# A change to a kernel

A Trainium2 kernel in raw Bass. Each change is traced through the code before it is run; then its result is given, and at the end why.

## The inputs

From the reference program:

~~~python
D_MODEL = 1024
BATCH = 1
SEQ = 256
DEPTH = 2
N_MEM = 256
D_FF = 2816
EPS = 1e-6
GLA_HEADS = 4
GLA_DK = D_MODEL // 2 // GLA_HEADS
GLA_DV = D_MODEL // GLA_HEADS
GLA_GATE_RANK = 16
GLA_GATE_TAU = 16.0
GLA_CHUNK = 64
MLA_HEADS = 8
MLA_Q_RANK = 384
MLA_KV_RANK = 256
MLA_NOPE = 128
MLA_ROPE = 64
MLA_DV = 128
ROPE_BASE = 10000.0
Q_BLOCK = 128
MEM_HEADS = 4
MEM_DH = 128
MEM_Q_WIDTH = MEM_HEADS * MEM_DH
MIX_WIDTH = D_MODEL + MEM_Q_WIDTH
GLA_WIDTHS = (GLA_HEADS * GLA_DK, GLA_HEADS * GLA_DK, GLA_HEADS * GLA_DV,
              GLA_GATE_RANK, GLA_HEADS * GLA_DV, MEM_Q_WIDTH)
GLA_IN = sum(GLA_WIDTHS)
GLA_SPLITS = tuple(int(c) for c in np.cumsum(GLA_WIDTHS)[:-1])
MLA_WIDTHS = (MLA_Q_RANK, MLA_KV_RANK, MLA_ROPE, MEM_Q_WIDTH)
MLA_IN = sum(MLA_WIDTHS)
MLA_SPLITS = tuple(int(c) for c in np.cumsum(MLA_WIDTHS)[:-1])
N_GLA = (DEPTH + 1) // 2
N_MLA = DEPTH // 2
DEPTH_2 = 1
D_MIX = D_MODEL
D_LRU = D_MIX // 2
LRU_HEADS = 8
CONV_WIDTH = 4
LRU_C = 8.0
def setup_inputs(seed=0):
    out = dict(first_inputs(seed))
    for name, value in second_inputs(seed + 1).items():
        if name != "x":
            out[name + "_2"] = value
    return out
def setup_inputs(seed=0):
    import zlib
    import numpy as np
    out = dict(_drawn_inputs(seed))
    spreads = {}
    factors = {'ffn1_norm': 3.083,
     'ffn2_norm': 3.936,
     'mem_norm': 7.709,
     'memq_norm': 8.0,
     'memk_norm': 8.0,
     'gla_out_norm': 4.093,
     'mla_q_norm': 8.0,
     'mla_kv_norm': 8.0,
     'mla_qn_norm': 8.0,
     'mla_qr_norm': 8.0,
     'mla_kn_norm': 8.0,
     'mla_kr_norm': 8.0,
     'norm1_g_2': 4.01,
     'conv_b_2': 3.542,
     'lru_ba_f_2': 29.041,
     'lru_bx_f_2': 27.014,
     'lru_ba_b_2': 33.028,
     'lru_bx_b_2': 21.443,
     'norm2_g_2': 4.974,
     'normf_g_2': 22.856}
    for name, (base, spread) in spreads.items():
        noise = np.random.default_rng([zlib.crc32(name.encode()), seed]).standard_normal(out[name].shape)
        drawn = base * np.exp(spread * noise) if base else spread * noise
        out[name] = __import__('jax').numpy.asarray(drawn.astype(out[name].dtype))
    for name, factor in factors.items():
        out[name] = (out[name] * factor).astype(out[name].dtype)
    return out
~~~

## The kernel

This version passes the check below. Parts that the changes do not touch are left out, as marked.

~~~python
from contextlib import ExitStack
import concourse.bass as bass
from concourse import mybir
import numpy as np
ALU = mybir.AluOpType
ACT = mybir.ActivationFunctionType
AX = mybir.AxisListType
F32 = mybir.dt.float32
F32R = mybir.dt.float32r
BF16 = mybir.dt.bfloat16
I32 = mybir.dt.int32
P = 128
D = 1024
KD = D // P
T = 256
# ... lines 16 to 22 stand in the diff
N_EVEN, N_ODD = (NCH + 1) // 2, NCH // 2
NFFN = 4
GH, GDK, GDV, GRANK, GC = 4, 128, 256, 16, 64
TAU = 16.0
MH, NOPE, ROPE, MDV = 8, 128, 64, 128
# ... lines 28 to 32 left out
CT = DL // P
CONV = 4
LRU_C = 8.0
NE, CAP, FE = 16, 32, 2048
# ... lines 37 to 41 left out
VROW = {}
def _pack(names):
    at = 0
    for name, n in names:
        VROW[name] = at
        at += n
    return at
NVA = _pack([("ffn1", 16), ("ffn2", 16), ("mix", 16), ("mem", 16), ("norm1", 8), ("norm2", 8), ("gla_b", 4),
             ("memq", 2), ("memk", 2), ("mlaq", 3), ("mlakv", 2), ("qn", 1), ("kn", 1), ("kr", 1), ("qr", 1),
             ("conv_w", 16), ("conv_b", 4)])
NVB = _pack([("ba_f", 4), ("ba_b", 4), ("bx_f", 4), ("bx_b", 4), ("lam_f", 4), ("lam_b", 4)])
C_ID, C_ONES, C_BLK, C_ROT, C_CAUSAL, C_GMASK, C_IOTA, C_PIDX, C_EPS, C_MEAN = 0, 128, 256, 384, 512, 640, 768, 800, 801, 802
NCONST = 930
NFOUR = 256 + 2 * T + 2 * T
def constants():
    c = np.zeros((P, NCONST), np.float32)
    i = np.arange(P)
    c[:, C_ID:C_ID + P] = np.eye(P)
    c[:, C_ONES:C_ONES + P] = 1.0
    c[:, C_BLK:C_BLK + P] = (i[:, None] // ROPE) == (i[None, :] // ROPE)
    rot = np.zeros((P, P), np.float32)
    h = ROPE // 2
    for m in range(P):
        if m % ROPE < h:
            rot[m + h, m] = -1.0
        else:
            rot[m - h, m] = 1.0
    c[:, C_ROT:C_ROT + P] = rot
    c[:, C_CAUSAL:C_CAUSAL + P] = np.where(i[None, :] <= i[:, None], 0.0, NEG)
    c[:, C_GMASK:C_GMASK + P] = (i[:, None] // GC == i[None, :] // GC) & (i[:, None] <= i[None, :])
    c[:, C_IOTA:C_IOTA + CAP] = 1.0 + np.arange(CAP)
    c[:, C_PIDX] = 1.0 + i % CAP
    c[:, C_EPS] = EPS
    c[:, C_MEAN:C_MEAN + P] = 1.0 / D
    return c
def rope_constants():
    inv = (np.float32(1.0) / (np.float32(10000.0) ** (np.arange(0, ROPE, 2, dtype=np.float32) / np.float32(ROPE))))
    ang = np.arange(T, dtype=np.float32)[:, None] * inv[None, :].astype(np.float32)
    cos, sin = np.cos(ang).T, np.sin(ang).T
    return np.concatenate([np.tile(cos, (4, 1)), np.tile(sin, (4, 1))], axis=1).astype(np.float32)
def fourier_constants():
    n = np.arange(P)
    wd = 2 * np.pi * ((n[:, None] * n[None, :]) % P) / P
    s = np.arange(T)
    ws = 2 * np.pi * ((s[:, None] * s[None, :]) % T) / T
    scale = 1.0 / np.sqrt(T * P)
    cs = np.cos(ws).reshape(TT, P, T).transpose(1, 0, 2).reshape(P, TT * T)
    ss = -np.sin(ws).reshape(TT, P, T).transpose(1, 0, 2).reshape(P, TT * T)
    return np.concatenate([np.cos(wd) * scale, np.sin(wd) * scale, cs, ss], axis=1).astype(np.float32)
def program(nc, A, out):
    ctx = ExitStack()
    with ctx:
        def sem(name):
            return ctx.enter_context(nc.semaphore(name))
        def place(name, n):
            at = -(-nc.sbuf_base // 32) * 32
            return ctx.enter_context(nc.sbuf_tensor(name, [P, n], F32)), at
# ... lines 99 to 104 left out
        top = [0]
# ... lines 106 to 110 left out
        xT = words(KD * T).rearrange("p (k t) -> p k t", k=KD)
        xn = words(TT * D).rearrange("p (t d) -> p t d", t=TT)
        xnT = words(KD * T).rearrange("p (k t) -> p k t", k=KD)
# ... lines 114 to 116 left out
        memhat = words(KD * T).rearrange("p (k t) -> p k t", k=KD)
        memT = words(KD * T).rearrange("p (k t) -> p k t", k=KD)
        cst = words(NCONST)
        ident, ones = cst[:, C_ID:C_ID + P], cst[:, C_ONES:C_ONES + P]
# ... lines 121 to 123 left out
        iota, pidx, epsc = cst[:, C_IOTA:C_IOTA + CAP], cst[:, C_PIDX:C_PIDX + 1], cst[:, C_EPS:C_EPS + 1]
        vec = words(NVA + NVB)
        lam8 = words(8)
        small = words(256)
        rrow = words(T)
        x = xnT.rearrange("p k t -> p (k t)").rearrange("p (t d) -> p t d", t=TT)
        sq = xn.rearrange("p t d -> p (t d)")
# ... lines 131 to 134 left out
        def hi(ap):
            n = 1
            for d in ap.shape[1:]:
                n *= d
            at = (bulk_at if ap.tensor.name == bulk.name else keep_at) + 4 * ap.offset
            key = (at, n)
            if key not in rounded:
                rounded[key] = nc.alloc_sbuf_tensor_at(f"part{at}", [P, n], F32R, offset=at)
            return bass.AP(rounded[key], 0, [[n, P]] + [list(d) for d in ap.ap[1:]])
# ... lines 144 to 146 left out
        def vcol(name, i=0):
            base = VROW[name] + (NVA if name in ("ba_f", "bx_f", "lam_f", "ba_b", "bx_b", "lam_b") else 0)
            return vec[:, base + i:base + i + 1]
        ps = ctx.enter_context(nc.psum_tensor("ps", [P, 8, HALF], F32))
        def bank(b):
            return ps[:, b, :]
        ybank = ps[:, 4:8, :].rearrange("p (t h) n -> p t h n", t=TT)
        def yT(k):
            return ps[:, 4 + k // 2, (k % 2) * T:(k % 2 + 1) * T]
        def slot(s):
            return wall[:, s * SLOT:(s + 1) * SLOT]
# ... lines 158 to 167 stand in the diff
        rope_loaded = sem("rope_loaded")
        four_loaded = sem("four_loaded")
# ... lines 170 to 172 left out
        gu_ready = [sem("gu_ready0"), sem("gu_ready1")]
# ... lines 174 to 176 left out
        gu_hi = sem("gu_hi")
        dn_hi = sem("dn_hi")
        gu_split = sem("gu_split")
# ... lines 180 to 187 left out
        x_ready = sem("x_ready")
# ... lines 189 to 203 left out
        nsq_done = sem("nsq_done")
# ... lines 205 to 209 left out
        x_turned = sem("x_turned")
        rwg_done = sem("rwg_done")
        gel_done = sem("gel_done")
        xnT_act = sem("xnT_act")
        xnT_dve = sem("xnT_dve")
# ... lines 215 to 221 stand in the diff
        lam_exp = sem("lam_exp")
        lam_done = sem("lam_done")
# ... lines 224 to 272 left out
        def plan(name, bnk, eng):
            count[eng] += 1
            where[name] = (len(order), bnk, eng, count[eng])
            order.append(name)
        def done(name):
            return where[name][0] + 1
        def out_of(name):
            _, _, eng, n = where[name]
            return (act_out if eng == "act" else dve_out), n
        def tbank(name):
            return bank(where[name][1])
# ... lines 284 to 292 left out
        def plan_heads(tag, n):
            for i in range(n + 3):
                if i < n:
                    plan(f"{tag}.sc{i}", (0, 1, 6)[i % 3], "act")
                if 2 <= i < n + 2:
# ... lines 298 to 305 stand in the diff
        g = 0
        for nm in [f"q{h}" for h in range(GH)] + [f"k{h}" for h in range(GH)] + ["al"] + [f"la{h}" for h in range(GH)]:
# ... lines 308 to 399 left out
        for L in range(2):
# ... lines 401 to 434 left out
        for key in mix_slots:
# ... lines 436 to 454 left out
        for n, key in enumerate(mix_slots):
# ... lines 456 to 470 left out
        def flat(ap):
            return ap.rearrange("p a b -> p (a b)")
# ... lines 473 to 476 left out
        PAR = (0, 0, 1, 1)
        def w_hi(f, b, i):
            return view((9232, 0)[1 - b if f == 3 else b] + i * SLOT, SLOT)
# ... lines 480 to 493 left out
        alow_w = view(17664, KD * GRANK).rearrange("p (k c) -> p k c", k=KD)
# ... lines 495 to 516 left out
        four = v3(11296, CT, T)
# ... lines 518 to 536 left out
        onesT = view(E0 + 10272, T)
        rw = flat(memT)[:, 0:KD * NE].rearrange("p (k e) -> p k e", k=KD)
# ... lines 539 to 545 stand in the diff
            if isinstance(c, int) and c < 2 and f != 2:
                if f:
                    eng.wait_ge(used, NCH * f)
            else:
                eng.wait_ge(used, NCH * f + c - 1)
        def filled(f, c, b):
            before = sum(N_EVEN if PAR[g] == b else N_ODD for g in range(f))
# ... lines 553 to 559 stand in the diff
        @block.sync
# ... lines 561 to 588 stand in the diff
                ffn_chunk(f, NCH - 1, p)
            def mix_loads(n0, n1):
                for n in range(n0, n1):
# ... lines 592 to 596 left out
                    if what.startswith("memkv"):
                        dst, src = s.rearrange("p (k n) -> p k n", k=KD), w8(A["mem_w_kv"][int(what[-1])], i * CW, CW)
                    elif what == "gla":
                        dst, src = s.rearrange("p (k n) -> p k n", k=KD), w8(A["gla_w_in"][0], i, CW)
                    elif what == "mla":
                        dst, src = s.rearrange("p (k n) -> p k n", k=KD)[:, :, 0:i[1]], w8(A["mla_w_in"][0], i[0], i[1])
                        if i[1] < CW:
                            sp.dma_start(s.rearrange("p (k n) -> p k n", k=KD)[:, :, i[1]:CW],
                                         w8(A["mla_w_in"][0], i[0] + P, ROPE)).then_inc(mix_ready[n % MIX_SLOTS], 16)
                    elif what == "uq":
# ... lines 607 to 613 left out
                        dst, c, width = parts[-1]
                        src = w8(A["mla_w_uq"][0], i * 384 + c, width)
                    elif what == "ukv":
                        dst = s.rearrange("p (k n) -> p k n", k=2)
                        src = w8(A["mla_w_ukv"][0], i * D, D)
                    elif what == "win2":
                        dst, src = s.rearrange("p (k n) -> p k n", k=KD), w8(A["w_in_2"], i * CW, CW)
                    elif what == "wout2":
                        dst = s.rearrange("p (j n) -> p j n", j=2)
                        src = A["w_out_2"].rearrange("(c j p) n -> c p j n", p=P, j=2)[i]
                    else:
                        dst = s.rearrange("p (j n) -> p j n", j=2)
                        src = A["w_out"][int(what[-1])].rearrange("(c j p) n -> c p j n", p=P, j=2)[i]
                    sp.dma_start(dst, src).then_inc(mix_ready[n % MIX_SLOTS], 16)
            def expert_loads(e, first):
                for i in range(12):
                    b = i % 6
                    if not first or i >= 6:
                        sp.wait_ge(moe_used, 12 * e + i - 5)
# ... lines 633 to 638 left out
                    dst = wide(b)
                    if first and i < 6:
                        if i == 2:
                            sp.wait_ge(tile_done, done("fo3"))
# ... lines 643 to 653 stand in the diff
            sp.dma_start(rope_t, A["rope"]).then_inc(rope_loaded, 16)
            mix_loads(NGLA, NMLA)
            ffn_loads(3)
            mix_loads(NMLA, len(mix_slots))
            sp.wait_ge(dn_used, NFFN * NCH)
# ... lines 659 to 661 left out
            for t in range(TT):
                sp.wait_ge(out_done, t + 1)
                sp.dma_start(out[0][t * P:(t + 1) * P, :], xn[:, t, :]).then_inc(stored, 16)
            sp.wait_ge(stored, 16 * TT)
        GAINS = [("ffn1", 0), ("mix", 0), ("ffn2", 0), ("ffn1", 8), ("mix", 8), ("ffn2", 8), ("norm1", 0), ("norm2", 0)]
# ... lines 667 to 717 left out
        def _(pe):
# ... lines 719 to 721 left out
            def end(ins):
                ins.then_inc(tile_done, 1)
            def fed(n, b):
                pe.wait_ge(xnT_dve, 4 * n + b + 1)
# ... lines 726 to 728 left out
            def zero_y():
                for b in range(4, 8):
                    pe.matmul(bank(b), zero_bf[0:1, 0:P], zero_bf[0:1, :], start=True, stop=False,
                              skip_group_check=True)
            def ffn(f):
                n, p = (0, 2, 3, 5)[f], PAR[f]
                q = 1 - p
                def terms(b, i, j, k):
                    w_l, w_h = [hi(s).rearrange("p (k n) -> p k n", k=KD) for s in (slot(3 * b + i), w_hi(f, b, i))]
# ... lines 738 to 745 stand in the diff
                            for i in range(2):
                                y = ps[:, 2 * b + j, i * T:(i + 1) * T]
# ... lines 748 to 754 stand in the diff
                        pe.wait_ge(gu_free, NCH * f + c - 1)
                    for j in range(2):
                        for i in range(2):
                            if j == 0:
                                pe.wait_ge(gu_split, (c + NCH * f) * 2 + i + 1)
                            y = ps[:, 2 * b + j, i * T:(i + 1) * T]
                            for k in range(KD):
                                for m, (w_, x_) in enumerate(terms(b, i, j, k)):
                                    ins = pe.matmul(y, w_, x_, start=(k == m == 0), stop=(k == KD - 1 and m == 2))
                    ins.then_inc(gu_used, 1)
                def down(c, b, first=False, last=False):
                    pe.wait_ge(dn_split, c + NCH * f + 1)
                    pe.wait_ge(hid_ready, c + NCH * f + 1)
                    w_l, w_h = [hi(s).rearrange("p (j n) -> p j n", j=2) for s in (slot(3 * b + 2), w_hi(f, b, 2))]
                    for d in range(KD):
                        for j in range(2):
                            wl, wh = [w[:, j, d * P:(d + 1) * P] for w in (w_l, w_h)]
                            h_h, h_l = hi(hid)[:, b, j, :], hi(hid_lo)[:, b, j, :]
                            for m, (w_, h_) in enumerate(((wh, h_h), (wh, h_l), (wl, h_h))):
                                ins = pe.matmul(yT(d), w_, h_, start=(first and d % 2 == j == m == 0),
                                                stop=(last and j == 1 and m == 2), skip_group_check=True)
                        if last and d in (1, 3, 5):
# ... lines 777 to 785 stand in the diff
                    down(2 * i - 1, q)
                    gate_up(2 * i + 1, q)
                    down(2 * i, p)
                gate_up(NCH - 1, p)
                down(NCH - 2, q)
                down(NCH - 1, p, last=True)
            def mem_turn():
# ... lines 793 to 802 left out
                for b in range(4):
                    pe.wait_ge(*out_of(f"mh{b}"))
# ... lines 805 to 908 left out
            def project_out():
                for n, s in enumerate(WOUT2):
# ... lines 911 to 914 left out
                    for d in range(KD):
                        for j in range(2):
                            ins = pe.matmul(yT(d), w[:, j, d * P:(d + 1) * P], mixT[:, 2 * s + j, :],
                                            start=(n == 0 and d % 2 == j == 0), stop=(n == 3 and j == 1),
                                            skip_group_check=True)
# ... lines 920 to 939 stand in the diff
            for w, c0 in (("q", 0), ("k", 512)):
                for h in range(GH):
                    wt = weights(("gla", c0 + (h // 2) * CW))
                    begin(f"{w}{h}")
                    end(turned_split(f"{w}{h}", wt, (h % 2) * P, XNT))
            begin("al")
            pe.wait_ge(alow_loaded, 16)
# ... lines 947 to 1174 left out
            def expert(e):
# ... lines 1176 to 1217 left out
                for t in range(TT):
                    for h in range(2):
                        ins = pe.matmul(ybank[:, t, h, :], pe_T[:, t, :], eout[:, h, :], start=False, stop=False,
                                        skip_group_check=True)
# ... lines 1222 to 1228 left out
        def _(act):
            chain = [0]
            def link(ins):
                chain[0] += 1
                ins.then_inc(act_chain, 1)
                act.wait_ge(act_chain, chain[0])
            def feed(n, late=True):
                gname, g0 = GAINS[n]
                for b in range(4):
                    act.wait_ge(x_ready, 4 * n + b + 1)
                    if late:
# ... lines 1240 to 1247 stand in the diff
                gname, g0 = GAINS[n]
                for b in range(4):
                    act.wait_ge(xs_done, 4 * (1, 4).index(n) + b + 1)
                    for k in (2 * b, 2 * b + 1):
                        ins = act.activation(hi(xnT)[:, k, :], xs[:, k, :], ACT.Copy, scale=vcol(gname, g0 + k))
                    ins.then_inc(xnT_act, 1)
            def split_gu(f, c, b):
                gu_landed(act, f, c, b)
                after(act, gu_used, f, c)
                for i in range(2):
                    act.activation(hi(w_hi(f, b, i)), slot(3 * b + i), ACT.Copy).then_inc(gu_hi, 1)
            def split_dn(f, c, b):
                dn_landed(act, f, c, b)
                after(act, dn_used, f, c)
                act.activation(hi(w_hi(f, b, 2)), slot(3 * b + 2), ACT.Copy).then_inc(dn_hi, 1)
            def split_mix(key):
                n = split_no[key]
                mslot_landed(act, key)
                if key in (("memkv0", 2), ("memkv1", 2)):
                    act.wait_ge(dn_used, (NCH, 3 * NCH)[key[0] == "memkv1"] - 1)
                if hi_before[n] is not None:
                    mix_slot_free(act, hi_before[n])
                act.activation(hi(mix_hi_part(key)), mslot(key), ACT.Copy).then_inc(mix_hi, 1)
# ... lines 1271 to 1274 left out
            def split_cat(L, first, last):
                for s in WOUT[L][first:last]:
                    act.activation(hi(catT_hi)[:, 2 * s:2 * s + 2, :], catT[:, 2 * s:2 * s + 2, :],
                                   ACT.Copy).then_inc(cat_hi, 1)
            def ffn(f):
                p = PAR[f]
# ... lines 1281 to 1294 stand in the diff
                        split_dn(f, c + 1, 1 - b)
                chunk(0, p)
# ... lines 1297 to 1308 left out
            def evac(name, dst, src=None, func=ACT.Copy, **kw):
                if where[name][2] != "act":
                    return
                act.wait_ge(tile_done, done(name))
                src = tbank(name)[:, 0:T] if src is None else src
                act.activation(dst, src, func, **kw).then_inc(act_out, 1)
# ... lines 1315 to 1358 left out
            def heads(kind):
                tag, n, causal_, _, at, before = kind
                for i in range(n + 2):
                    if i < n:
                        act.wait_ge(mx_done, before + i + 1)
                        for t in range(TT):
                            m = (t + 1) * P if causal_ else T
                            ins = act.activation(pp[:, i % 4, t, 0:m], tbank(f"{tag}.sc{i}")[:, t * T:t * T + m], ACT.Exp,
                                                 bias=stat(at, i, 2)[:, t:t + 1], scale=head_scale(causal_),
                                                 accum_out=stat(at, i, 4)[:, t:t + 1])
                        ins.then_inc(act_out, 1)
                    if i >= 2:
# ... lines 1371 to 1373 left out
                        if causal_:
                            act.activation(pT[:, h % 2, 0:T], bk[:, 0:T], ACT.Copy)
# ... lines 1376 to 1396 stand in the diff
            act.dma_start(gout, A["gla_out_norm"][0].partition_broadcast(P)).then_inc(gout_loaded, 16)
            mem_kv(0, 1)
            for w, c0, dst in (("q", 0, q_T), ("k", 512, k_T)):
# ... lines 1400 to 1404 left out
            evac("al", al_T[0:GRANK, :], tbank("al")[0:GRANK, 0:T])
            for h in range(GH):
                evac(f"la{h}", gt1[:, h, :], func=ACT.Identity, bias=vcol("gla_b", h))
            for h in range(GH):
# ... lines 1409 to 1414 stand in the diff
            act.activation(qe, gt1, ACT.Exp, scale=1.0 / TAU).then_inc(g_exp, 1)
            act.activation(ke, gt1, ACT.Exp, scale=-1.0 / TAU).then_inc(g_exp, 1)
            act.wait_ge(g_diff, 3)
            act.activation(kdec, kdec, ACT.Exp, scale=1.0 / TAU).then_inc(g_exp, 1)
# ... lines 1419 to 1593 left out
        def _(dve):
            chain = [0]
            def link(ins):
                chain[0] += 1
                ins.then_inc(dve_chain, 1)
                dve.wait_ge(dve_chain, chain[0])
# ... lines 1600 to 1615 left out
            def feed(n, factor):
                for b in range(4):
                    take(n, b, factor)
                    if b:
                        low(n, b - 1, xT)
                low(n, 3, xT)
# ... lines 1622 to 1632 left out
            def split_gu(f, c, b):
                for i in range(2):
                    dve.wait_ge(gu_hi, (c + NCH * f) * 2 + i + 1)
                    dve.tensor_tensor(hi(slot(3 * b + i)), slot(3 * b + i), as32(w_hi(f, b, i)), ALU.subtract).then_inc(gu_split, 1)
# ... lines 1637 to 1661 left out
            def lambdas():
                dve.wait_ge(lam_exp, 1)
# ... lines 1664 to 1676 left out
                dve.tensor_scalar(lam8, pl, LRU_C, None, ALU.mult).then_inc(lam_done, 1)
            def ffn(f):
                n, p = (0, 2, 3, 5)[f], PAR[f]
                q = 1 - p
                split_gu(f, 1, q)
# ... lines 1682 to 1689 stand in the diff
                    dve.tensor_tensor(gate_sb[:, b], ps[:, 2 * b:2 * b + 2, 0:T], r2, ALU.mult).then_inc(ga_done, 1)
                    dve.tensor_tensor(up_sb, ps[:, 2 * b:2 * b + 2, T:2 * T], r2, ALU.mult).then_inc(gu_free, 1)
                    dve.wait_ge(gu_free, c + NCH * f + 1)
                    dve.wait_ge(gate_done, c + NCH * f + 1)
                    dve.tensor_tensor(gate_sb[:, b], gate_sb[:, b], up_sb, ALU.mult).then_inc(hid_full, 1)
                    after(dve, dn_used, f, c)
                    dve.wait_ge(hid_full, c + NCH * f + 1)
# ... lines 1697 to 1702 stand in the diff
                        split_dn(f, c + 1, 1 - b)
                chunk(0, p)
# ... lines 1705 to 1718 left out
            def mem_rows_normed():
                dve.wait_ge(mem_ssq, 3)
                link(dve.reciprocal(small[:, 18:20], small[:, 18:20]))
                for t in range(TT):
                    dve.tensor_scalar(mem_rows[:, t, :], mem_rows[:, t, :], small[:, 18 + t:19 + t], None,
                                      ALU.mult).then_inc(mem_n, 1)
                for b in range(4):
                    evac(f"mh{b}", memhat[:, 2 * b:2 * b + 2, :], tbank(f"mh{b}"))
            def evac(name, dst, src=None):
                if where[name][2] != "dve":
                    return
                dve.wait_ge(tile_done, done(name))
                dve.tensor_copy(dst, tbank(name)[:, 0:T] if src is None else src).then_inc(dve_out, 1)
# ... lines 1732 to 1751 left out
            def heads(kind):
                tag, n, causal_, cat0, at, before = kind
                for i in range(n + 3):
# ... lines 1755 to 1767 left out
                    if 1 <= i <= n:
# ... lines 1769 to 1771 left out
                        for t in range(TT):
                            m = (t + 1) * P if causal_ else T
                            pr = pp[:, h % 4, t, 0:m]
                            ins = dve.tensor_scalar(pr, pr, stat(at, h, 6)[:, t:t + 1], None, ALU.mult)
                        ins.then_inc(pn_done, 1)
                    if i >= 3:
# ... lines 1778 to 1788 stand in the diff
            mem_kv(0, 1)
            for w, c0, dst in (("q", 0, q_T), ("k", 512, k_T)):
# ... lines 1791 to 1800 left out
                    dve.tensor_scalar(gt1[:, h, :], tbank(name)[:, 0:T], vcol("gla_b", h), None,
                                      ALU.add).then_inc(dve_out, 1)
# ... lines 1803 to 1959 left out
                link(dve.tensor_scalar(c, ul[:, i, 0:T], vcol("conv_w", i), vcol("conv_b", i), ALU.mult, ALU.add))
                for k in range(1, CONV):
                    ins = dve.scalar_tensor_tensor(out=c, in0=ul[:, i, k:k + T], scalar=vcol("conv_w", 4 * k + i), in1=c,
                                                   op0=ALU.mult, op1=ALU.add)
# ... lines 1964 to 2041 left out
            def expert(e):
# ... lines 2043 to 2048 left out
                dve.tensor_copy(flat(pe_T), bank(1)[:, 0:TT * P]).then_inc(peT_ready, 1)
# ... lines 2050 to 2056 left out
            for t in range(TT):
                root = small[:, 16 + t:17 + t]
                dve.wait_ge(root_done, t + 1)
                link(dve.reciprocal(root, root))
                dve.scalar_tensor_tensor(out=xn[:, t, :], in0=x[:, t, :], scalar=root, in1=normf,
# ... lines 2062 to 2072 stand in the diff
                ins.then_inc(pool_chain, 1)
                pool.wait_ge(pool_chain, chain[0])
            def split_mix(key):
                pool.wait_ge(mix_hi, split_no[key] + 1)
                pool.wait_ge(mix_split, split_no[key])
                pool.tensor_tensor(hi(mslot(key)), mslot(key), as32(mix_hi_part(key)), ALU.subtract).then_inc(mix_split, 1)
            def norm_sum(n):
                for b in range(1, 4):
                    pool.wait_ge(nsq_done, 4 * n + b + 1)
                    pool_link(pool.tensor_tensor(sq[:, 0:2 * T], sq[:, 0:2 * T], sq[:, 2 * b * T:2 * (b + 1) * T], ALU.add))
                pool.tensor_tensor(sq[:, 0:T], sq[:, 0:T], sq[:, T:2 * T], ALU.add).then_inc(sum_done, 1)
            def mem_gain(L):
                for k in range(KD):
                    ins = pool.tensor_scalar(memT[:, k, :], memhat[:, k, :], vcol("mem", KD * L + k), None, ALU.mult)
                pool_link(ins)
                pool_link(pool.tensor_copy(hi(memH), memT))
                pool.tensor_tensor(hi(memT), memT, as32(memH), ALU.subtract).then_inc(memT_done, 1)
# ... lines 2090 to 2096 stand in the diff
            pool.memset(resetm, 1.0).then_inc(reset_ready, 1)
            pool.wait_ge(reset_ready, 1)
# ... lines 2099 to 2130 left out
            pool.tensor_tensor(rw, rw, vec[:, VROW["norm2"]:VROW["norm2"] + KD].unsqueeze(2).broadcast_to([P, KD, NE]),
                               ALU.mult).then_inc(rwg_done, 1)
# ... lines 2133 to 2135 left out
            for t in range(TT):
# ... lines 2137 to 2139 left out
                pool.tensor_tensor(hi(xn)[:, t, :], xn[:, t, :], as32(xn_hi)[:, t, :], ALU.subtract).then_inc(xn_low, 1)
# ... lines 2141 to 2152 left out
            with pool.Fori(1, NE) as e:
                pool.wait_ge(moe_used, 12 * e - 4)
# ... lines 2155 to 2184 stand in the diff
lru_ba_f_2 lru_wx_f_2 lru_bx_f_2 lru_lam_f_2 lru_wa_b_2 lru_ba_b_2 lru_wx_b_2 lru_bx_b_2 lru_lam_b_2 w_out_2 norm2_g_2
w_router_2 w_gate_2 w_up_2 w_down_2 normf_g_2""".split()
def kernel(**inputs):
    import numpy as _np
    import concourse.bacc as _bacc
    from concourse import mybir as _mybir
    from concourse.bass_utils import run_bass_kernel_spmd as _run
# ... lines 2192 to 2199 stand in the diff
    program(nc, args, out)
    r = _run(nc, [arrays], core_ids=[0])
    return r.results[0]["out_0"]
~~~

## The check

Each version is built for the chip and then run in the instruction-level simulator with its race detector on. The run must end, and the outputs must be finite and agree with the reference within bounds. A version can fail by a data race, a semaphore race, a deadlock, NaN or inf, wrong values, a read of memory that it has not written, or a refusal by the build. The simulator fills memory that was never written with NaN and refuses most reads of bytes that still belong to an earlier tile. The race detector takes semaphore waits and drains, with what follows from them, as order. Queue order serves between TensorE's matmuls and transposes, except in the row-tile case below; on another engine it does not order a compute instruction's write after an earlier compute instruction's read, whatever the distance. It also counts as data races, when nothing orders them, two engines on one PSUM bank and 32-partition quadrant, reads included; two matmuls from different row tiles of one tiling mode into one bank and quadrant; and two Pool instructions in which different Q7 cores both read or both write the same 16 partitions, the cores being counted from each operand's start partition. A wait on an engine's compute instruction covers its earlier compute instructions. Most reads of SBUF or PSUM bytes last written under another tensor's name are refused, padding included.

## Change 1, to the kernel above

~~~diff
--- before.py
+++ after.py
@@ -16,7 +16,6 @@
 TT = T // P
 FF = 2816
 EPS = 1e-6
-VEC_SP, VEC_ACT = 8, 9
 HALF = 512
 CW = 256
 NCH = FF // CW
@@ -158,10 +157,11 @@
         def wide(b):
             w = (1, 2, 0, 3, 4, 5)[b]
             return wall[:, 2 * w * SLOT:2 * (w + 1) * SLOT]
-        start_loads = sem("start_loads")
+        ident_loaded = sem("ident_loaded")
+        const_loaded = sem("const_loaded")
+        x_loaded = [sem("x_loaded0"), sem("x_loaded1")]
         mem_loaded = sem("mem_loaded")
-        vec_act = sem("vec_act")
-        start_zero = sem("start_zero")
+        gate0_loaded = sem("gate0_loaded")
         alow_loaded = sem("alow_loaded")
         alpha_loaded = sem("alpha_loaded")
         gout_loaded = sem("gout_loaded")
@@ -215,7 +215,6 @@
         memT_done = sem("memT_done")
         stored = sem("stored")
         vec_loaded = sem("vec_loaded")
-        vec_pool = sem("vec_pool")
         zero_ready = sem("zero_ready")
         mem_ssq = sem("mem_ssq")
         mem_n = sem("mem_n")
@@ -298,8 +297,6 @@
                     plan(f"{tag}.tr{i - 2}", 2 + i % 2, "act")
                 if i >= 3:
                     plan(f"{tag}.pv{i - 3}", 4 + i % 2, "dve")
-        plan("va", 0, "dve")
-        plan("vb", 1, "dve")
         for b in range(4):
             plan(f"mh{b}", 4 + b, alt[b % 2])
         plan_mem(0)
@@ -539,7 +536,6 @@
         slot_rows = v3(E0 + 10656, TT, NE)
         normf = flat(memT)[:, KD * NE:KD * NE + D]
         gain2 = flat(memT)[:, KD * NE + D:KD * NE + D + KD]
-        vrow = slot(9)[:, 0:2 * P].rearrange("p (a b) -> p a b", a=2)
         mem_rows = slot(8).rearrange("p (t d) -> p t d", t=TT)
         block = ctx.enter_context(nc.Block())
         def after(eng, used, f, c):
@@ -553,7 +549,7 @@
             return before, c - (b ^ PAR[f])
         def gu_landed(eng, f, c, b):
             before, k = filled(f, c, b)
-            eng.wait_ge(gu_ready[b], 32 * (before + 1) + k * 16)
+            eng.wait_ge(gu_ready[b], 32 * (before + 1) - 16 * (b == 0) + k * 16)
         def dn_landed(eng, f, c, b):
             before, k = filled(f, c, b)
             eng.wait_ge(dn_ready[b], 16 * (before + 1) + k * 8)
@@ -561,28 +557,37 @@
         def _(sp):
             def w8(w, c0, n):
                 return w.rearrange("(k p) n -> p k n", p=P)[:, :, c0:c0 + n]
-            def ffn_chunk(f, c, b):
+            def gu_loads(f, c, b):
                 L, second = f // 2, f % 2
-                wg, wu, wd = [A[f"ffn{second + 1}_w_{n}"][L] for n in ("gate", "up", "down")]
+                wg, wu = [A[f"ffn{second + 1}_w_{n}"][L] for n in ("gate", "up")]
                 after(sp, gu_used, f, c)
                 if f % 2 and isinstance(c, int) and c == 1:
                     sp.wait_ge(wout_used, (3, CAT // 2 + 3)[f // 2])
                 for i, w in enumerate((wg, wu)):
                     src = w.rearrange("(k p) n -> p k n", p=P)[:, :, bass.ds(c * CW, CW)]
-                    sp.dma_start(slot(3 * b + i).rearrange("p (k n) -> p k n", k=KD), src).then_inc(gu_ready[b], 16)
+                    landing = gate0_loaded if isinstance(c, int) and f == c == i == 0 else gu_ready[b]
+                    sp.dma_start(slot(3 * b + i).rearrange("p (k n) -> p k n", k=KD), src).then_inc(landing, 16)
+            def dn_load(f, c, b):
+                wd = A[f"ffn{f % 2 + 1}_w_down"][f // 2]
                 after(sp, dn_used, f, c)
                 if f % 2 and isinstance(c, int) and c == 1:
                     sp.wait_ge(wout_used, (CAT // 2, CAT)[f // 2])
                 src = wd.rearrange("(j p) n -> p j n", p=P)[:, bass.ds(c * 2, 2), :]
                 sp.dma_start(slot(3 * b + 2).rearrange("p (j n) -> p j n", j=2), src).then_inc(dn_ready[b], 16)
+            def ffn_chunk(f, c, b):
+                gu_loads(f, c, b)
+                dn_load(f, c, b)
             def ffn_loads(f):
                 p = PAR[f]
-                ffn_chunk(f, 0, p)
                 if f == 0:
+                    gu_loads(0, 0, p)
+                    gu_loads(0, 1, 1 - p)
+                    dn_load(0, 0, p)
                     sp.dma_start(mem_rows, A["mem"][0].rearrange("(t p) d -> p t d", p=P)).then_inc(mem_loaded, 16)
-                    for dst, src in vec_loads(vrow, A)[:VEC_SP]:
-                        sp.dma_start(dst, src).then_inc(vec_loaded, 16)
-                ffn_chunk(f, 1, 1 - p)
+                    dn_load(0, 1, 1 - p)
+                else:
+                    ffn_chunk(f, 0, p)
+                    ffn_chunk(f, 1, 1 - p)
                 with sp.Fori(1, N_ODD) as i:
                     ffn_chunk(f, 2 * i, p)
                     ffn_chunk(f, 2 * i + 1, 1 - p)
@@ -643,11 +648,10 @@
                         if i == 3:
                             sp.wait_ge(wout_used, CAT + KD // 2)
                     sp.dma_start(dst, src).then_inc(moe_ready[b], 16)
-            sp.dma_start(cst[:, :], A["const"]).then_inc(start_loads, 16)
-            sp.dma_start(xn, A["x"][0].rearrange("(t p) d -> p t d", p=P)).then_inc(start_loads, 16)
-            sp.wait_ge(start_zero, 1)
+            sp.dma_start(ident, A["const"][:, C_ID:C_ID + P]).then_inc(ident_loaded, 16)
+            for t in range(TT):
+                sp.dma_start(xn[:, t, :], A["x"][0][t * P:(t + 1) * P, :]).then_inc(x_loaded[t], 16)
             ffn_loads(0)
-            sp.dma_start(alow_w, w8(A["gla_w_in"][0], 2048, GRANK)).then_inc(alow_loaded, 16)
             mix_loads(0, NGLA)
             ffn_loads(1)
             ffn_loads(2)
@@ -738,8 +742,9 @@
                     w_l, w_h = [w[:, k, j * P:(j + 1) * P] for w in (w_l, w_h)]
                     return (w_h, hi(xnT)[:, k, :]), (w_h, hi(xT_lo)[:, k, :]), (w_l, hi(xnT)[:, k, :])
                 def gate_up_first(b):
-                    pe.wait_ge(gu_split, NCH * f * 2 + 2)
-                    for k in range(KD):
+                    if f:
+                        pe.wait_ge(gu_split, NCH * f * 2 + 2)
+                    for k in range(KD if f else 0):
                         if k % 2 == 0:
                             fed(n, k // 2)
                         for j in range(2):
@@ -748,7 +753,22 @@
                                 for m, (w_, x_) in enumerate(terms(b, i, j, k)):
                                     ins = pe.matmul(y, w_, x_, start=(k == i == m == 0), stop=(k == KD - 1 and m == 2),
                                                     skip_group_check=True)
+                    for m in range(0 if f else 3):
+                        for i in range(2):
+                            pe.wait_ge((gu_hi, gu_hi, gu_split)[m], i + 1)
+                            for k in range(KD):
+                                if i == 0 and k % 2 == 0:
+                                    if m == 0:
+                                        pe.wait_ge(xnT_act, k // 2 + 1)
+                                    if m == 1:
+                                        fed(n, k // 2)
+                                for j in range(2):
+                                    w_, x_ = terms(b, i, j, k)[m]
+                                    ins = pe.matmul(ps[:, 2 * b + j, i * T:(i + 1) * T], w_, x_, start=(k == i == m == 0),
+                                                    stop=(k == KD - 1 and m == 2), skip_group_check=True)
                     ins.then_inc(gu_used, 1)
+                    if f == 0:
+                        pe.wait_ge(const_loaded, 16)
                     mean_square(n, bank(4)).then_inc(rsum_done, 1)
                 def gate_up(c, b):
                     if not (isinstance(c, int) and c < 2):
@@ -777,9 +797,9 @@
                             ins.then_inc(y_bank, 1)
                     ins.then_inc(dn_used, 1)
                 gate_up_first(p)
+                gate_up(1, q)
                 if f == 0:
                     mem_turn()
-                gate_up(1, q)
                 down(0, p, first=True)
                 with pe.Fori(1, N_ODD) as i:
                     gate_up(2 * i, p)
@@ -920,20 +940,13 @@
                         if n == 3 and d in (1, 3, 5):
                             ins.then_inc(y_bank, 1)
                     ins.then_inc(wout_used, 1)
-            pe.wait_ge(start_loads, 32)
-            for b in range(4):
-                for kk in range(2):
-                    for t in range(TT):
-                        k = 2 * b + kk
-                        ins = pe.transpose(yT(k)[:, t * P:(t + 1) * P], xn[:, t, k * P:(k + 1) * P], ident)
-                ins.then_inc(x_turned, 1)
-            pe.wait_ge(vec_loaded, 16 * VEC_SP)
-            pe.wait_ge(vec_act, 16 * VEC_ACT)
-            pe.wait_ge(vec_pool, 16 * (NVEC_DMA - VEC_SP - VEC_ACT))
-            for i, name in enumerate(("va", "vb")):
-                end(pe.transpose(tbank(name)[:, 0:P], vrow[:, i, :], ident))
-            for name in ("va", "vb"):
-                pe.wait_ge(*out_of(name))
+            pe.wait_ge(ident_loaded, 16)
+            for t in range(TT):
+                pe.wait_ge(x_loaded[t], 16)
+                for k in range(KD):
+                    ins = pe.transpose(yT(k)[:, t * P:(t + 1) * P], xn[:, t, k * P:(k + 1) * P], ident)
+                    if t and k % 2:
+                        ins.then_inc(x_turned, 1)
             ffn(0)
             mem_kv(0, 1)
             fed(1, 3)
@@ -1240,8 +1253,10 @@
                         for k in (2 * b, 2 * b + 1):
                             ins = act.activation(hi(xnT)[:, k, :], xT[:, k, :], ACT.Copy, scale=vcol(gname, g0 + k))
                         ins.then_inc(xnT_act, 1)
-                    act.activation(sq[:, b * 2 * T:(b + 1) * 2 * T], flat(xT[:, 2 * b:2 * b + 2, :]),
-                                   ACT.Square).then_inc(nsq_done, 1)
+                    squares(b)
+            def squares(b):
+                act.activation(sq[:, b * 2 * T:(b + 1) * 2 * T], flat(xT[:, 2 * b:2 * b + 2, :]),
+                               ACT.Square).then_inc(nsq_done, 1)
             def root(of):
                 act.activation(rrow, of, ACT.Sqrt, bias=epsc).then_inc(r_root, 1)
             def feed_normed(n):
@@ -1281,14 +1296,23 @@
                 q = 1 - p
                 split_gu(f, 1, q)
                 split_dn(f, 0, p)
+                if f == 0:
+                    act.wait_ge(mem_loaded, 16)
+                    for t in range(TT):
+                        act.activation(memT[:, 4 * t:4 * t + 4, :], mem_rows[:, t, :], ACT.Square,
+                                       accum_out=small[:, 18 + t:19 + t]).then_inc(mem_ssq, 1)
+                    act.wait_ge(const_loaded, 16)
                 act.wait_ge(rsum_done, f + 1)
                 root(bank(4)[:, 0:T])
                 if f == 0:
-                    for b in range(4):
-                        evac(f"mh{b}", memhat[:, 2 * b:2 * b + 2, :], tbank(f"mh{b}"))
+                    act.wait_ge(mem_ssq, 2)
+                    act.activation(small[:, 18:20], small[:, 18:20], ACT.Sqrt, bias=epsc, scale=1.0 / D).then_inc(mem_ssq, 1)
                 def chunk(c, b, gu=True, dn=True):
                     act.wait_ge(ga_done, c + NCH * f + 1)
                     act.activation(gate_sb[:, b], gate_sb[:, b], ACT.Silu).then_inc(gate_done, 1)
+                    if isinstance(c, int) and f == c == 0:
+                        for b_ in range(4):
+                            evac(f"mh{b_}", memhat[:, 2 * b_:2 * b_ + 2, :], tbank(f"mh{b_}"))
                     if gu:
                         split_gu(f, c + 2, b)
                     if dn:
@@ -1376,21 +1400,22 @@
                             act.activation(pT[:, h % 2, 3 * P:4 * P], bk[:, 3 * P:4 * P], ACT.Copy).then_inc(act_out, 1)
                         else:
                             act.activation(pT[:, h % 2, :], bk, ACT.Copy).then_inc(act_out, 1)
-            act.wait_ge(start_zero, 1)
-            for dst, src in vec_loads(vrow, A)[VEC_SP:VEC_SP + VEC_ACT]:
-                act.dma_start(dst, src).then_inc(vec_act, 16)
-            split_gu(0, 0, 0)
-            act.wait_ge(*out_of("va"))
-            feed(0)
-            act.wait_ge(mem_loaded, 16)
-            for t in range(TT):
-                act.activation(memT[:, 4 * t:4 * t + 4, :], mem_rows[:, t, :], ACT.Square,
-                               accum_out=small[:, 18 + t:19 + t]).then_inc(mem_ssq, 1)
-            act.wait_ge(mem_ssq, 2)
-            act.activation(small[:, 18:20], small[:, 18:20], ACT.Sqrt, bias=epsc, scale=1.0 / D).then_inc(mem_ssq, 1)
-            act.wait_ge(*out_of("vb"))
-            link(act.activation(lam8, vec[:, NVA + 16:NVA + 24], ACT.Abs))
-            act.activation(small[:, 20:28], lam8, ACT.Exp, scale=-1.0).then_inc(lam_exp, 1)
+            act.dma_start(vec, A["vecs"][:, 0:NVA + NVB]).then_inc(vec_loaded, 16)
+            act.wait_ge(vec_loaded, 16)
+            gname, g0 = GAINS[0]
+            for b in range(4):
+                act.wait_ge(x_ready, b + 1)
+                for k in (2 * b, 2 * b + 1):
+                    ins = act.activation(hi(xnT)[:, k, :], xT[:, k, :], ACT.Copy, scale=vcol(gname, g0 + k))
+                ins.then_inc(xnT_act, 1)
+            act.wait_ge(gate0_loaded, 16)
+            act.activation(hi(w_hi(0, 0, 0)), slot(0), ACT.Copy).then_inc(gu_hi, 1)
+            gu_landed(act, 0, 0, 0)
+            act.activation(hi(w_hi(0, 0, 1)), slot(1), ACT.Copy).then_inc(gu_hi, 1)
+            act.dma_start(cst[:, P:NCONST], A["const"][:, P:NCONST]).then_inc(const_loaded, 16)
+            act.dma_start(alow_w, A["vecs"][:, NVA + NVB:NVEC].rearrange("p (k c) -> p k c", k=KD)).then_inc(alow_loaded, 16)
+            for b in range(4):
+                squares(b)
             ffn(0)
             feed(1, late=False)
             act.dma_start(alpha_w[0:GRANK, :], A["gla_w_alpha"][0]).then_inc(alpha_loaded, 16)
@@ -1409,6 +1434,8 @@
                 act.wait_ge(*out_of(f"la{h}"))
             link(act.activation(bcum, gt1, ACT.Abs))
             link(act.activation(bcum, bcum, ACT.Exp, scale=-1.0))
+            link(act.activation(lam8, vec[:, NVA + 16:NVA + 24], ACT.Abs))
+            act.activation(small[:, 20:28], lam8, ACT.Exp, scale=-1.0).then_inc(lam_exp, 1)
             act.activation(bcum, bcum, ACT.Ln, bias=1.0).then_inc(g_ln, 1)
             act.wait_ge(g_diff, 2)
             act.activation(qi, bcum, ACT.Exp, scale=1.0 / TAU).then_inc(g_exp, 1)
@@ -1682,8 +1709,6 @@
                 split_dn(f, 0, p)
                 inverse(n).then_inc(r_done, 1)
                 dve.wait_ge(r_done, f + 1)
-                if f == 0:
-                    mem_rows_normed()
                 def chunk(c, b, gu=True, dn=True):
                     r2 = rrow.unsqueeze(1).broadcast_to([P, 2, T])
                     dve.wait_ge(gu_used, c + NCH * f + 1)
@@ -1697,6 +1722,8 @@
                     dve.tensor_copy(hi(hid)[:, b], gate_sb[:, b]).then_inc(hid_hi, 1)
                     dve.wait_ge(hid_hi, c + NCH * f + 1)
                     dve.tensor_tensor(hi(hid_lo)[:, b], gate_sb[:, b], as32(hid)[:, b], ALU.subtract).then_inc(hid_ready, 1)
+                    if isinstance(c, int) and f == c == 0:
+                        mem_rows_normed()
                     if gu:
                         split_gu(f, c + 2, b)
                     if dn:
@@ -1778,11 +1805,10 @@
                         evac(f"{tag}.pv{i - 3}", catT[:, cat0 + i - 3, :])
             for b in range(4):
                 take(0, b, None)
-            evac("va", vec[:, 0:NVA], tbank("va")[:, 0:NVA])
-            evac("vb", vec[:, NVA:NVA + NVB], tbank("vb")[:, 0:NVB])
-            split_gu(0, 0, 0)
+            dve.wait_ge(vec_loaded, 16)
             for b in range(4):
                 low(0, b, xT)
+            split_gu(0, 0, 0)
             ffn(0)
             for b in range(4):
                 take(1, b, 0.5)
@@ -2062,11 +2088,7 @@
                                          op0=ALU.mult, op1=ALU.mult).then_inc(out_done, 1)
         @block.gpsimd
         def _(pool):
-            pool.memset(flat(vrow), 0.0).then_inc(start_zero, 1)
             pool.memset(zero_bf[:, :], 0.0).then_inc(zero_ready, 1)
-            pool.wait_ge(start_zero, 1)
-            for dst, src in vec_loads(vrow, A)[VEC_SP + VEC_ACT:]:
-                pool.dma_start(dst, src).then_inc(vec_pool, 16)
             chain = [0]
             def pool_link(ins):
                 chain[0] += 1
@@ -2090,7 +2112,7 @@
             norm_sum(0)
             for b in range(4):
                 pool.wait_ge(*out_of(f"mh{b}"))
-            pool.wait_ge(*out_of("va"))
+            pool.wait_ge(vec_loaded, 16)
             mem_gain(0)
             norm_sum(1)
             pool.wait_ge(tile_done, done("mv0.11"))
@@ -2155,30 +2177,20 @@
                 tokens(e)
                 pool.wait_ge(tr_done, 2 * e)
                 hots(e)
-def vec_loads(vrow, A):
-    def rows(i, at, n, w=P, c=0):
-        return vrow[at:at + n, i, c:c + w]
-    L = []
-    for name, key in (("ffn1", "ffn1_norm"), ("ffn2", "ffn2_norm"), ("mix", "mix_norm"), ("mem", "mem_norm")):
-        L.append((rows(0, VROW[name], 16), A[key].rearrange("l (k p) -> (l k) p", p=P)))
-    for name, key in (("norm1", "norm1_g_2"), ("norm2", "norm2_g_2")):
-        L.append((rows(0, VROW[name], 8), A[key].rearrange("(k p) -> k p", p=P)))
-    L.append((rows(0, VROW["gla_b"], 4), A["gla_b_alpha"].rearrange("l (k p) -> (l k) p", p=P)))
-    L.append((rows(0, VROW["memq"], 2), A["memq_norm"]))
-    L.append((rows(0, VROW["memk"], 2), A["memk_norm"]))
-    L.append((rows(0, VROW["mlaq"], 3), A["mla_q_norm"].rearrange("l (k p) -> (l k) p", p=P)))
-    L.append((rows(0, VROW["mlakv"], 2), A["mla_kv_norm"].rearrange("l (k p) -> (l k) p", p=P)))
-    L.append((rows(0, VROW["qn"], 1), A["mla_qn_norm"]))
-    L.append((rows(0, VROW["kn"], 1), A["mla_kn_norm"]))
-    for name, key in (("kr", "mla_kr_norm"), ("qr", "mla_qr_norm")):
-        for c in (0, ROPE):
-            L.append((rows(0, VROW[name], 1, ROPE, c), A[key]))
-    L.append((rows(0, VROW["conv_w"], 16), A["conv_w_2"].rearrange("w (k p) -> (w k) p", p=P)))
-    L.append((rows(0, VROW["conv_b"], 4), A["conv_b_2"].rearrange("(k p) -> k p", p=P)))
-    for name in ("ba_f", "bx_f", "ba_b", "bx_b", "lam_f", "lam_b"):
-        L.append((rows(1, VROW[name], 4), A[f"lru_{name}_2"].rearrange("(k p) -> k p", p=P)))
-    return L
-NVEC_DMA = 25
+def vectors(v):
+    def rows(key):
+        return v[key].reshape(-1, P)
+    top = [rows(k) for k in ("ffn1_norm", "ffn2_norm", "mix_norm", "mem_norm", "norm1_g_2", "norm2_g_2", "gla_b_alpha",
+                             "memq_norm", "memk_norm", "mla_q_norm", "mla_kv_norm", "mla_qn_norm", "mla_kn_norm")]
+    top += [np.concatenate([v[k], v[k]], axis=1) for k in ("mla_kr_norm", "mla_qr_norm")]
+    top += [rows("conv_w_2"), rows("conv_b_2")]
+    top += [rows(f"lru_{n}_2") for n in ("ba_f", "ba_b", "bx_f", "bx_b", "lam_f", "lam_b")]
+    low_rank = v["gla_w_in"][0][:, 2048:2048 + GRANK].reshape(KD, P, GRANK).transpose(1, 0, 2).reshape(P, KD * GRANK)
+    return np.ascontiguousarray(np.concatenate([np.concatenate(top).T, low_rank], axis=1))
+NVEC = NVA + NVB + KD * GRANK
+_PACKED = """ffn1_norm ffn2_norm mix_norm mem_norm norm1_g_2 gla_b_alpha memq_norm memk_norm mla_q_norm mla_kv_norm mla_qn_norm
+mla_kn_norm mla_kr_norm mla_qr_norm conv_w_2 conv_b_2 lru_ba_f_2 lru_ba_b_2 lru_bx_f_2 lru_bx_b_2 lru_lam_f_2
+lru_lam_b_2""".split()
 _INS = """x mem ffn1_norm ffn1_w_gate ffn1_w_up ffn1_w_down ffn2_norm ffn2_w_gate ffn2_w_up ffn2_w_down mix_norm w_out
 mem_norm mem_w_kv memq_norm memk_norm gla_w_in gla_w_alpha gla_b_alpha gla_out_norm mla_w_in mla_q_norm mla_kv_norm
 mla_w_uq mla_w_ukv mla_qn_norm mla_qr_norm mla_kn_norm mla_kr_norm norm1_g_2 w_in_2 conv_w_2 conv_b_2 lru_wa_f_2
@@ -2192,8 +2204,10 @@
     nc = _bacc.Bacc("TRN2", target_bir_lowering=False, num_devices=1)
     arrays, args = {}, {}
     host = {name: _np.ascontiguousarray(inputs[name]) for name in _INS}
-    host.update(const=constants(), rope=rope_constants(), four=fourier_constants())
+    host.update(const=constants(), rope=rope_constants(), four=fourier_constants(), vecs=vectors(host))
     for name, a in host.items():
+        if name in _PACKED:
+            continue
         arrays[f"in_{name}"] = a
         args[name] = nc.dram_tensor(f"in_{name}", a.shape, _mybir.dt.from_np(a.dtype), kind="ExternalInput").ap()
     out = nc.dram_tensor("out_0", (1, T, D), F32, kind="ExternalOutput").ap()
~~~

### Trace

1. Hunks in order.
- `VEC_SP`, `VEC_ACT`, `start_loads`, `vec_act`, `start_zero`, `vec_pool`, `vrow` and the plans `va`, `vb` go; `ident_loaded`, `const_loaded`, `x_loaded[0..1]`, `gate0_loaded` come.
- `gu_landed`: 16 less for b = 0.
- SP: `ffn_chunk` splits into `gu_loads`/`dn_load`; f = 0 is reordered; `ident` and two `xn` halves load separately.
- PE `gate_up_first`: new f = 0 order (m, i, k, j), banks 0, 1; waits `gu_hi`, `gu_split`, `xnT_act`, `const_loaded`.
- PE: `mem_turn()` moves after `gate_up(1, q)`; transposes run t-outer into banks 4 to 7.
- ACT: `squares`; memory squares, `Sqrt` and `mh` evacuations move into `ffn(0)`; new start; DMAs of `vec`, `cst[:, P:]`, `alow_w`; `lam8` moves later.
- DVE: `mem_rows_normed()` moves into chunk 0; `vec_loaded` wait; `split_gu(0, 0, 0)` after `low`.
- Pool: `vec_loaded` wait; `vrow` memset gone.
- Host: `vectors`, `_PACKED`.

2. `gu_ready` counts. Chunk (0,0) sends gate to `gate0_loaded`, up to `gu_ready[0]`: 16. `gu_landed(act,0,0,0)`: 32 − 16 + 0 = 16, met only by the up load, since chunk 2's loads wait `gu_used >= 1`. c = 2: 32 − 16 + 32 = 48 = 16 + 32. c = 10: 16 + 160 = 176 = 16 + 5·32. f = 1, c = 0: before = 6, 224 − 16 = 208 = 176 + 32. For b = 1, c = 1 needs 32 and gets two loads. `dn_ready` keeps one load per chunk. Counts agree.

3. Transposes. With t = 1, `x_turned` rises at k = 1, 3, 5, 7: four increments, one per finished bank 4 + k//2. The Trainium skill, "PSUM — Partial Sum Buffer", states that matmuls complete in program order, so the t = 0 writes are covered. While DVE takes bank 4, PE writes banks 5 to 7. `ident` and each half have their own semaphore at 16.

4. Packing. NVA = 64 + 16 + 4 + 4 + 5 + 4 + 20 = 117, NVB = 24, NVEC = 141 + 128 = 269. `top` follows `_pack`: kn, kr, qr, conv_w, conv_b, then ba_f, ba_b, bx_f, bx_b, lam_f, lam_b. The (1,64) rope gains doubled give (1,128). `low_rank` is p, k, c, matching the rearrange. `norm2_g_2` stays an input. `vec` readers: ACT, DVE and Pool each wait `vec_loaded >= 16`, one DMA.

5. New PE order. `start=(k == i == m == 0)` holds once per j, so once per bank; i = 1, m = 0, k = 0 finds cleared bits in columns 256..511 and overwrites. m = 0 waits `gu_hi >= 1, 2` and `xnT_act >= 1..4`; m = 1 waits `fed(0, 0..3)`; m = 2 waits `gu_split >= 1, 2`. DVE's split rewrites `slot(0..1)`, which PE reads only at m = 2. ACT gives `gu_hi` 1, 2 at its start; `split_gu(0,1,1)` gives 3, 4, as DVE expects.

6. Readers of `cst[:, P:]`. PE waits `const_loaded` before `mean_square`; ACT waits before `root` and the `Sqrt` with `epsc`. DVE's later readers follow `mh` results, which follow PE's wait. The two writes to `cst` are disjoint columns.

7. Can the moved memory work deadlock? PE: gate_up_first, mean_square, gate_up(1), mem_turn, down(0). ACT: split_gu(1), split_dn(0), memory squares, root, `Sqrt` (`mem_ssq` 3), Silu 0, evacuations. DVE: split_gu(1), split_dn(0), inverse, chunk 0, `mem_rows_normed` (needs `mem_ssq >= 3`, gives `mem_n`, then waits `mh` tiles). gate_up(1) needs `gu_split >= 4`, given before DVE's chunk 0. Silu 0 needs `ga_done >= 1` and precedes ACT's evacuations, so `gate_done >= 1` arrives. `mem_turn` then fills banks 4 to 7; ACT's `root` read of bank 4 precedes the `Sqrt` that DVE's wait on `mem_ssq >= 3` covers. The body of `mem_turn` is left out, including its wait on `mem_n`. SP's `mem_rows` load comes after unguarded loads only. The chain resolves without a cycle.

8. `squares(b)` writes `sq`, which is `xn`; PE's transposes read `xn`. ACT waited `x_ready >= 4`, which follows DVE's take of bank 7, after the last transpose; `take` is left out. All four squares now come after that wait, so the changed transpose order is covered.

9. `alow_w` DMA. It was issued on SP after `ffn_loads(0)`, whose last `dn_load(0,10)` waits `dn_used >= 9` and whose `gu_loads` waits `gu_used >= 9`. Now it is issued at the start, after waits on `vec_loaded`, `x_ready`, `gate0_loaded`, `gu_ready[0]` only. It writes `view(17664, 128)`. Does FFN 0 use words 17664..17791? `w_hi(0,0,i)` starts at 9232 + i·SLOT; a slot holds KD·CW = 2048 words, so the three parts span 9232..15376, and b = 1 spans 0..6144. Both are clear. `gate_sb`, `up_sb`, `hid`, `hid_lo`, `xT_lo` are placed in left-out lines, so an overlap cannot be shown. One printed bound: before the change, chunks 9 and 10 were still running when this DMA was issued, so buffers used by every chunk are not at 17664 unless the old version raced too; that argument rests on the old SP waits, not on addresses. PE reads after `alow_loaded >= 16`.

10. Moved `lam8` pair. The neighbours on ACT: `link(Exp bcum)`, then `link(Abs lam8)`, then `Exp` into `small[:, 20:28]`, then `Ln` of `bcum`. The `bcum` read-after-write is closed by the first link; `lam8` by the second. Are words 20..27 of `small` in use then? Words 18..19 hold memory statistics; `stat` offsets are left out. DVE's `lambdas()` waits `lam_exp >= 1`. If DVE called it before the `la{h}` evacuations that ACT waits for, DVE would wait on ACT and ACT on DVE. The call site is left out: it is not in the printed DVE start (take, low, split, `ffn(0)`), nor in the printed parts of `ffn`. If it follows the `la` step but precedes DVE's use of `g_ln`, ACT reaches the increment without needing more from DVE. The printed lines show no cycle.

11. Memory squares write scratch to `memT`; Pool's `mem_gain(0)` rewrites it after `out_of(mh)`, and ACT's `mh` evacuations come after the squares, so that wait covers them. DVE's reciprocal on `small[:, 18:20]` follows `mem_ssq >= 3`.

12. Removed blocks. The `va`/`vb` plans go together with their `end`, `evac` and `out_of` uses; `done` and `out_of` are computed from the plan, so the counts shift together. `start_zero` guarded only `vrow` in `slot(9)`. PE's wait on `va`/`vb` freed banks 0, 1, which now have no earlier user. ACT's DMAs are plain copies of one dtype, which the Trainium skill, "DMA: Bandwidth & Descriptors", allows on that queue; rows are contiguous runs of 141, 802 and 128 words.

13. Weighing. No printed line yields a certain fault. Possible ones depend on left-out lines: the `lambdas()` call site (deadlock), the neighbours of word 17664 and of `small[:, 20:28]` (race). The riskiest new access is PE's early read of `w_hi` and `xnT`, closed by `pe.wait_ge((gu_hi, gu_hi, gu_split)[m], i + 1)` and `pe.wait_ge(xnT_act, k // 2 + 1)`. The version is expected to pass.

Verdict before the run: it passes the check (chance of passing: 66 in 100).

### Result

The version passed the check. It also gave the right result on a Trainium2 chip.

## Why change 1 passed

A near version failed with a data race:

~~~text
PsumBankConflict: PSUM bank conflict (core 0): Activation READ(ps) and the earlier DVE READ(ps) both use PSUM bank 4, partitions 0-31, and nothing orders them: the earlier instruction is DVE instruction #1 and engine Activation is only synchronized with DVE instructions through #0.
Prior Instruction I-8326 : DVE TensorCopy wait:S[x_turned]>=1 out=[dt.float32@keep_set:[[13952, 128], [1, 512]]] in=[dt.float32@ps_set+2048:[[4096, 128], [1, 512]]]  update:S[x_ready]++1
[cut]
~~~

From that version to this one:

~~~diff
--- before.py
+++ after.py
@@ -1405,7 +1405,7 @@
             gname, g0 = GAINS[0]
             for b in range(4):
-                act.wait_ge(x_turned, b + 1)
+                act.wait_ge(x_ready, b + 1)
                 for k in (2 * b, 2 * b + 1):
-                    ins = act.activation(hi(xnT)[:, k, :], yT(k), ACT.Copy, scale=vcol(gname, g0 + k))
+                    ins = act.activation(hi(xnT)[:, k, :], xT[:, k, :], ACT.Copy, scale=vcol(gname, g0 + k))
                 ins.then_inc(xnT_act, 1)
             act.wait_ge(gate0_loaded, 16)
@@ -1416,5 +1416,4 @@
             act.dma_start(alow_w, A["vecs"][:, NVA + NVB:NVEC].rearrange("p (k c) -> p k c", k=KD)).then_inc(alow_loaded, 16)
             for b in range(4):
-                act.wait_ge(x_ready, b + 1)
                 squares(b)
             ffn(0)
~~~

The tightest place is ACT's new start loop, which fills `hi(xnT)` while DVE empties the transposed `xn` out of PSUM banks 4 to 7.

The near version waited `act.wait_ge(x_turned, b + 1)` and read `yT(k)`. For k = 0, 1 that is bank 4 + k//2 = 4. DVE's copy, I-8326, also waits `x_turned >= 1` and reads `ps_set+2048`, which is 4 × 512, so bank 4. One increment releases both engines and no wait links them. The message says ACT was synchronized with DVE only through #0, while the copy is #1.

The deciding rule is in the check and in the message: two engines may not use one bank and quadrant unordered, even when both only read. The Trainium skill, "PSUM — Partial Sum Buffer", reports that this read-read pair raises a collision error on trn2 and can return wrong data.

This version waits `act.wait_ge(x_ready, b + 1)` and reads `xT[:, k, :]` in SBUF. I-8326 is the instruction that increments `x_ready`, so DVE alone reads those banks at the start and ACT reads finished data. The same wait reaches 4 before `squares(b)` runs, so the separate wait there could go. The older `feed` used the same `x_ready` wait and `xT` source.

The trace in hindsight. Steps 3 and 8 came nearest: they tracked banks 4 to 7 and ACT's `x_ready >= 4` wait, but step 3 weighed only PE against DVE and never stated that ACT reads `xT` rather than `yT(k)`. Step 13 named PE's early read of `w_hi` and `xnT` as riskiest, not the access the near version broke. Step 1 is wrong in one detail: ACT's `mh` evacuations were already in `ffn(0)`, and the change moves them into its chunk 0, after the `Silu`, where step 7 places them. Steps 7, 8, 9 and 10 rested on left-out lines (`mem_turn`, `take`, buffer placement, the `lambdas()` call site, `stat`). The message confirms, for bank 4, step 8's assumption that DVE's PSUM copy increments `x_ready`. The pass settles the doubts about word 17664, `small[:, 20:28]` and a `lam_exp` deadlock.

To carry over. When a change starts a second engine earlier on freshly transposed or multiplied data, check whether it reads the PSUM bank or the SBUF copy, and which engine increments the semaphore it waits on. Two engines released by the same TensorE increment onto one bank and quadrant, with nothing that orders one after the other, conflict even if both only read.
